# A change to a kernel

A Trainium2 kernel in raw Bass. Each change is traced through the code before it is run; then its result is given, and at the end why.

## The inputs

From the reference program:

~~~python
D_MODEL = 1024
BATCH = 1
SEQ = 256
DEPTH = 2
CTX_LEN = 256
GRID_W = 64
HEAD_DIM = 64
D_MIX = D_MODEL
SSD_WIDTH = 3 * D_MIX // 8
SSD_HEADS = SSD_WIDTH // HEAD_DIM
SSD_GROUPS = 2
SSD_STATE = 64
SSD_CHUNK = 128
HYENA_WIDTH = D_MIX // 4
HYENA_ORDER = 2
HYENA_BANDS = 16
HYENA_POS_DIM = 1 + 2 * HYENA_BANDS
HYENA_FILTER_HIDDEN = 64
MLSTM_WIDTH = D_MIX - SSD_WIDTH - HYENA_WIDTH
MLSTM_HEADS = MLSTM_WIDTH // HEAD_DIM
MLSTM_CHUNK = 128
SHORT_CONV = 3
N_GROUPS = 4
EXPERTS_PER_GROUP = 8
N_EXPERTS = N_GROUPS * EXPERTS_PER_GROUP
TOP_K_IN_GROUP = 2
EXPERT_HIDDEN = 256
N_MOD = 6
EPS = 1e-6
SSD_CONV_CH = SSD_WIDTH + 2 * SSD_GROUPS * SSD_STATE
IN_SIZES = (SSD_WIDTH, SSD_CONV_CH, 2 * SSD_HEADS, (HYENA_ORDER + 1) * HYENA_WIDTH,
            2 * MLSTM_WIDTH, MLSTM_WIDTH, MLSTM_WIDTH, 4 * MLSTM_HEADS)
IN_COLS = sum(IN_SIZES)
kernel_name = 'hybrid_ssd_hyena_mlstm_hmoe_dit'
~~~

The reference program's inputs, by name, type and shape:

~~~text
x: float32 [1, 256, 1024]
c: float32 [1, 1024]
ctx: float32 [1, 256, 1024]
c_ctx: float32 [1024]
w_mod: float32 [2, 1024, 6144]
b_mod: float32 [2, 6144]
norm1_w: float32 [2, 1024]
norm2_w: float32 [2, 1024]
w_in: float32 [2, 1024, 3364]
w_out: float32 [2, 1024, 1024]
ssd_conv_w: float32 [2, 3, 640]
ssd_conv_b: float32 [2, 640]
ssd_dt_bias: float32 [2, 2, 6]
ssd_a_log: float32 [2, 2, 6]
ssd_d: float32 [2, 6]
ssd_norm_w: float32 [2, 384]
hy_conv_w: float32 [2, 3, 768]
hy_conv_b: float32 [2, 768]
hy_pos_w1: float32 [2, 33, 64]
hy_pos_b1: float32 [2, 64]
hy_pos_w2: float32 [2, 64, 64]
hy_pos_b2: float32 [2, 64]
hy_pos_w3: float32 [2, 64, 1024]
hy_freq: float32 [2, 64]
hy_decay: float32 [2, 2, 2, 256]
hy_skip: float32 [2, 2, 256]
ml_conv_w: float32 [2, 3, 768]
ml_conv_b: float32 [2, 768]
ml_gate_b: float32 [2, 2, 2, 6]
ml_norm_w: float32 [2, 384]
grp_router_w: float32 [2, 1024, 4]
grp_router_b: float32 [2, 4]
exp_router_w: float32 [2, 1024, 32]
exp_router_b: float32 [2, 32]
moe_w_gate: float32 [2, 4, 8, 1024, 256]
moe_w_up: float32 [2, 4, 8, 1024, 256]
moe_w_down: float32 [2, 4, 8, 256, 1024]
final_norm_w: float32 [1024]
~~~

## The kernel

This version passes the check below. Parts that the changes do not touch are left out, as marked.

~~~python
from contextlib import ExitStack
import concourse.bass as bass
from concourse import mybir
import numpy as np
F32 = mybir.dt.float32
U32 = mybir.dt.uint32
I32 = mybir.dt.int32
BF16 = mybir.dt.bfloat16
ALU = mybir.AluOpType
ACT = mybir.ActivationFunctionType
AX = mybir.AxisListType
P = 128
D = 1024
KB = D // P
L = 256
DEPTH = 2
NT = 4
GRID_W = 64
ROWS = L // GRID_W
HD = 64
HEADS = 6
MIXW = HEADS * HD
# ... lines 23 to 38 left out
BANKS = 8
# ... lines 40 to 45 left out
ITEMS = EXPERTS + MORE_ITEMS
# ... lines 47 to 54 stand in the diff
BACK = (1, 0, 3, 2)
MIX_ORDER = ((0, 1, 3, 2), (3, 2))
# ... lines 57 to 72 stand in the diff
    def tick(self, sem, *names, by=1):
        self.count[sem] = self.count.get(sem, 0) + by
        for n in names:
            self.at[n] = (sem, self.count[sem])
        return by
    def due(self, name):
        assert self.first or name in self.at, name
        sem, value = self.at.get(name, ("dve_done", 1000))
        return self.sems[sem], value
def build(nc, A, out, at, first):
    tally = Tally(at, first)
    tick, due = tally.tick, tally.due
    with ExitStack() as ctx:
        def sb(name, cols, dt=F32):
            return ctx.enter_context(nc.sbuf_tensor(name, [P, cols], dt))
        def sem(name):
            tally.sems[name] = ctx.enter_context(nc.semaphore(name))
            return tally.sems[name]
        pe_done, act_done, dve_done = sem("pe_done"), sem("act_done"), sem("dve_done")
        cond_in = sem("cond_in")
        mod_bias_in, nw_in = sem("mod_bias_in"), [sem(f"nw{l}_in") for l in range(DEPTH)]
        dft_in = sem("dft_in")
        hidden_in, taps_in = ([sem(f"{n}{l}_in") for l in range(DEPTH)] for n in ("hidden", "taps"))
        consts_in, x_in, norm_in, out_written = sem("consts_in"), sem("x_in"), sem("norm_in"), sem("out_written")
        params_in = [sem(f"params{l}_in") for l in range(DEPTH)]
        slot_in = [sem(f"slot{s}_in") for s in range(MOE_SLOTS)]
        route_in = [sem(f"route{l}_in") for l in range(DEPTH)]
        rows_in = [sem(f"rows{b}_in") for b in range(4)]
# ... lines 101 to 106 stand in the diff
        more_rows_in = [sem(f"more_rows{l}_in") for l in range(DEPTH)]
        more_rows_out = [sem(f"more_rows{l}_out") for l in range(DEPTH)]
        more_weights = [sem(f"more_weights{l}_in") for l in range(DEPTH)]
# ... lines 110 to 112 left out
        ident = sb("ident", P)
        ident16 = sb("ident16", P, BF16)
        ones = sb("ones", P)
        mask16 = sb("mask16", 2 * P, BF16)
        keep = sb("keep", 4 * P)
# ... lines 118 to 126 left out
        pcol = sb("pcol", P)
# ... lines 128 to 133 stand in the diff
        wgr = sb("wgr", KB * 64)
# ... lines 135 to 143 left out
        modc = sb("modc", DEPTH * 6 * KB * 2)
        ab = sb("ab", 4 * KB * 2)
        grow = sb("grow", 2 * D)
        small = sb("small", 64)
        xbc = sb("xbc", 5 * 512)
        qkT = sb("qkT", 6 * 512)
        hyT = sb("hyT", 6 * 512)
# ... lines 151 to 155 left out
        xtok = sb("xtok", NT * 512)
        ktok = sb("ktok", NT * MIXW)
        ysum = sb("ysum", NT * MIXW)
        hsum = sb("hsum", NT * MIXW)
# ... lines 160 to 165 left out
        w3 = ktok[:, 0:1024]
# ... lines 167 to 173 stand in the diff
        dftn_v = dftn[:, :].rearrange("p (q t f) -> p q t f", q=2, t=2)
# ... lines 175 to 186 left out
        modc_v = modc[:, :].rearrange("p (l m k s) -> p l m k s", l=DEPTH, m=6, s=2)
        ab_v = ab[:, :].rearrange("p (n k s) -> p n k s", n=4, s=2)
        grow_v = grow[:, :].rearrange("p (s d) -> p s d", s=2)
# ... lines 190 to 205 left out
        U, SP, CUM, EX, ES, ND, MX, RL, RS = (big_v[:, r, :] for r in range(9))
        t1, t2, t3 = (ysum[:, 512 * r:512 * r + 512] for r in range(3))
# ... lines 208 to 214 left out
        nds_v = nds.rearrange("p (h c) -> p h c", h=HEADS)
        zt_v = ktok[:, 0:1024].rearrange("p (t n) -> p t n", t=2)
        yf_v = xtok[:, :].rearrange("p (b n) -> p b n", b=4)
        ht1, ht2 = hsum[:, 0:512], hsum[:, 512:1024]
        fin, squares, attended = hT[:, 1536:1920], hT[:, 1920:2304], hfilt[:, 2048:2560]
# ... lines 220 to 226 stand in the diff
        item_hot = hyT[:, 2 * NT * P:2 * NT * (P + 2 * ITEMS)].rearrange("p (n v i) -> p n v i", n=2 * NT, v=2)
# ... lines 228 to 412 left out
        def _(pe):
            def product(name):
                n = len(products)
                products.append(name)
                at[("bank", name)] = n % BANKS
                if n >= BANKS:
                    old = products[n - BANKS]
                    pe.wait_ge(*due(("read", old)))
                    if old[0] == "down":
                        pe.wait_ge(*due(("read left", old)))
                return banks[n % BANKS]
            def made(name, *also):
                return tick("pe_done", ("made", name), *also)
            def mm(o, a, b, s=True, e=True, **k):
                return nc.tensor.matmul(o, a, b, start=s, stop=e, **k)
# ... lines 428 to 490 left out
            for l in range(DEPTH):
# ... lines 492 to 529 left out
                def part_after():
                    i = chunks[0]
                    chunks[0] += 1
                    if 0 < i <= len(early):
                        for vector in vectors_after(early[i - 1:i]):
                            mod_vector(*vector)
                    if i < len(early):
                        modulation(*early[i])
# ... lines 538 to 606 left out
                def tokens(c):
# ... lines 608 to 612 left out
                    last.then_inc(pe_done, made(("xtok", l, c)))
# ... lines 614 to 618 left out
                    last.then_inc(pe_done, made(("ktok", l, c)))
                def scan_columns(c):
                    b = product(("cols", l, c))
                    pe.wait_ge(*due(("rows", l)))
# ... lines 623 to 632 stand in the diff
                gate_sums()
# ... lines 634 to 643 left out
                token_major("v", range(2))
# ... lines 645 to 665 stand in the diff
                    if c < t0:
# ... lines 667 to 677 left out
                    for g in range(2):
                        b = product(("cb", l, u, g))
                        mm(b[:, 0:P], xbc_v[64 * g:64 * g + 64, 3, ck], xbc_v[64 * g:64 * g + 64, 4, ck]).then_inc(pe_done, made(("cb", l, u, g)))
# ... lines 681 to 699 left out
                def outputs_of(u):
                    i, d, c = units[u]
                    ck = slice(c * P, (c + 1) * P)
                    if c >= t0:
# ... lines 704 to 715 left out
                        if i > 0:
                            b = product(("yi", l, u))
                            pe.wait_ge(*due(("state", l, u - 2)))
                            mm(b[:, 0:384], xbc_v[:, 4, ck], sst_v[:, d, :]).then_inc(pe_done, made(("yi", l, u)))
# ... lines 720 to 723 left out
                    if i < NT - 1:
                        b = product(("ss", l, u))
                        pe.wait_ge(*due(("prep", l, u)))
                        for g in range(2):
                            last = mm(b[64 * g:64 * g + 64, 192 * g:192 * g + 192], xtok_v[:, c, 384 + 64 * g:384 + 64 * g + 64],
# ... lines 729 to 734 stand in the diff
                                      ve_v[:, h, :])
                        last.then_inc(pe_done, made(("cs", l, u)))
                pe.wait_ge(*due(("g4", l)))
                pe.wait_ge(*due(("silu qk", l, 2)))
                weights_of(0)
                for u in range(len(units)):
# ... lines 741 to 748 stand in the diff
                    for part in mods_of_unit(l, u):
# ... lines 750 to 752 left out
                def gate_rows(n):
# ... lines 754 to 761 stand in the diff
                    for tile in (t,) if l or t < 2 else order[2:]:
                        pe.wait_ge(*due(("read", ("ymt", l, tile))))
# ... lines 764 to 769 left out
                    if q:
                        used = [("used", ("wout", l, q)) for q in range(4)] if (t, half) == (order[-1], 1) else []
                        last.then_inc(pe_done, made(("out", l, t, half), *used))
# ... lines 773 to 779 left out
                def router(t):
# ... lines 781 to 786 left out
                    for half in range(2):
# ... lines 788 to 791 left out
                        last.then_inc(pe_done, made(("h2 rows", l, t, half)))
# ... lines 793 to 796 left out
                mixed(order[0])
                for n, t in enumerate(order):
# ... lines 799 to 804 stand in the diff
                        mixed(order[1])
                        gate_rows(0)
                    b = product(("out", l, t, 1))
                    out_quarter(t, 1, 0, b)
# ... lines 809 to 817 stand in the diff
                ranks = product(("rank", l))
                pe.wait_ge(*due((f"route{l}_in",)))
# ... lines 820 to 919 left out
        def consumer(who, eng, sem_name):
            done = tally.sems[sem_name]
            def step(ins, *names):
                ins.then_inc(done, tick(sem_name, ("own", who), *names))
                eng.wait_ge(*due(("own", who)))
            def bank(name):
                return banks[at[("bank", name)]]
            def stage_end(l, stage):
                eng.drain().then_inc(done, tick(sem_name, ("end", who, l, stage)))
                for other in ("pe", "act", "dve"):
                    if other != who:
                        eng.wait_ge(*due(("end", other, l, stage)))
            return step, bank, stage_end
        @block.gpsimd
        def _(pool):
# ... lines 935 to 937 left out
            def scatter(src, at_):
                return nc.gpsimd.indirect_dma_start(pair_rows, bass.IndirectOffsetOnAxis(at_, 0), src, None,
# ... lines 940 to 945 stand in the diff
                        rows_out[t % 2], tick(f"rows{t % 2}_out", ("h2 written", l, t % 2), by=16))
# ... lines 947 to 986 left out
                pool.drain().then_inc(pool_done, tick("pool_done", ("pairs written", l)))
        @block.scalar
        def _(act):
            step, bank, stage_end = consumer("act", act, "act_done")
            def fn(o, i, f, *names, **k):
                step(nc.scalar.activation(o, i, f, **k), *names)
            act.wait_ge(*due(("cond_in",)))
            act.wait_ge(*due(("condp zero",)))
            act.wait_ge(*due(("small ones",)))
# ... lines 996 to 1004 stand in the diff
# ... lines 1005 to 1016 left out
            for l in range(DEPTH):
# ... lines 1018 to 1051 left out
                def part_after():
                    if chunks[0] < len(early):
                        mod_rows(*early[chunks[0]])
                    chunks[0] += 1
# ... lines 1056 to 1068 left out
                for blk in range(6):
                    a0 = n0 if blk < 3 else 0
                    act.wait_ge(*due(("conv", "qk", l, blk)))
# ... lines 1072 to 1087 stand in the diff
                    act.wait_ge(*due(("made", ("v", l, t))))
                    b = bank(("v", l, t))
                    fn(va_v[:, t, :, 0:HD], b[:, 0:384].rearrange("p (h c) -> p h c", h=HEADS), ACT.Copy,
                       ("read", ("v", l, t)))
                def scan_rows():
                    act.wait_ge(*due(("g4", l)))
                    fn(EX, U, ACT.Exp)
                    for c in range(NT):
                        fn(ES[:, c * P:(c + 1) * P], RS[:, c * P:(c + 1) * P], ACT.Exp, bias=small[:, 8 + c:9 + c])
                    fn(ND[64:128, :], MX[64:128, :], ACT.Exp, ("rows", l), scale=-1.0)
                def tokens(c):
                    act.wait_ge(*due(("made", ("xtok", l, c))))
                    b = bank(("xtok", l, c))
                    fn(xtok_v[:, c, :], b[:, :], ACT.Copy, ("read", ("xtok", l, c)))
                    act.wait_ge(*due(("made", ("ktok", l, c))))
                    b = bank(("ktok", l, c))
                    fn(ktok_v[:, c, :], b[:, 0:384], ACT.Copy, ("read", ("ktok", l, c)))
                def scan_columns(c):
                    act.wait_ge(*due(("made", ("cols", l, c))))
# ... lines 1107 to 1115 stand in the diff
                def o_rows(t):
# ... lines 1117 to 1144 stand in the diff
                    if c < t0:
# ... lines 1146 to 1157 left out
                def gated_squares(t):
                    act.wait_ge(*due(("gated", l, t)))
                    fn(squares, ys_v[:, t, :], ACT.Square, ("ssq", l, t), scale=(HD / MIXW) ** 0.5,
                       accum_out=mix_stats(t)[:, 6:7])
                def mix_root(t):
                    act.wait_ge(*due(("mix inverse", l, t)))
                    fn(mix_stats(t), mix_stats(t), ACT.Sqrt, ("mix rstd", l, t))
                def mixed(t):
# ... lines 1166 to 1177 left out
                order = MIX_ORDER[l]
                segments(0)
# ... lines 1180 to 1212 stand in the diff
                    act.wait_ge(*due(("x attended", l, t)))
# ... lines 1214 to 1219 stand in the diff
                    for k in range(4):
                        names = [("read", ("h2", l, t, 0)), ("h2T", l, t, "act")] if k == 3 else []
                        fn(hT_v[:, k, t * P:(t + 1) * P], b[:, k * P:(k + 1) * P], ACT.Identity, *names,
                           scale=ab_v[:, 2, k, s:s + 1], bias=ab_v[:, 3, k, s:s + 1])
                    for half in range(2):
# ... lines 1225 to 1233 stand in the diff
                fn(small[:, 28:32], small[:, 28:32], ACT.Exp, ("r4", l))
# ... lines 1235 to 1242 left out
                for j in range(items_now):
                    if j >= 2:
                        act.wait_ge(*due(("hid", l, j - 2)))
                    act.wait_ge(*due(("made", ("gate up", l, j))))
# ... lines 1247 to 1268 left out
        def _(dve):
            step, bank, stage_end = consumer("dve", dve, "dve_done")
            V = nc.vector
            def ts(o, a, s1, s2, op0, op1, *names):
                step(V.tensor_scalar(o, a, s1, s2, op0, op1) if op1 is not None else
                     V.tensor_scalar(o, a, s1, None, op0), *names)
            def tt(o, a, b, op, *names):
                step(V.tensor_tensor(o, a, b, op), *names)
            def stt(o, a, s, b, op0, op1, *names):
                step(V.scalar_tensor_tensor(o, a, s, b, op0, op1), *names)
            def copy(o, a, *names):
                step(V.tensor_copy(o, a), *names)
            MUL, ADD, SUB, MAX, MIN = ALU.mult, ALU.add, ALU.subtract, ALU.max, ALU.min
            step(V.memset(gcolp[:, :], 0.0), ("gcolp zero",))
            step(V.memset(condp[:, :], 0.0), ("condp zero",))
            step(V.memset(small[:, :], 1.0), ("small ones",))
            step(V.memset(wgr[:, :], 0.0), ("wgr zero",))
# ... lines 1286 to 1291 stand in the diff
            step(V.memset(cst[:, :], 0.0))
            step(V.memset(hT[:, :], 0.0))
            def mod_columns(l, m):
                dve.wait_ge(*due(("mod_bias_in",)))
                dve.wait_ge(*due(("made", ("modc", l, m))))
# ... lines 1297 to 1348 left out
            for l in range(DEPTH):
# ... lines 1350 to 1408 left out
                def part_after():
                    i = chunks[0]
                    chunks[0] += 1
                    if 0 < i <= len(early):
                        for vector in vectors_after(early[i - 1:i]):
                            mod_columns(*vector)
# ... lines 1415 to 1457 left out
                dve.wait_ge(*due(("made", ("gate sums", l))))
# ... lines 1459 to 1462 left out
                sp_in, na = t3, U
                ts(sp_in, b[:, :], gcolp[:, 0:1], tcol[:, 3:4], ADD, MUL, ("read", ("gates", l, 0)))
                stt(na, sp_in, -1.0, sp_in, MUL, MIN, ("g1", l))
                s_, m_ = slice(0, 64), slice(64, 128)
                dve.wait_ge(*due(("made", ("gates", l, 1))))
                b = bank(("gates", l, 1))
# ... lines 1469 to 1486 stand in the diff
                        part_after()
# ... lines 1488 to 1531 stand in the diff
                for m in range(2):
                    copy(last_ex[64 * m:64 * m + 32, :], EX[64 * m:64 * m + 32, P - 1::P])
# ... lines 1534 to 1536 left out
                units = [(i, d, i if d == 0 else BACK[i]) for i in range(NT) for d in range(2)]
# ... lines 1538 to 1557 left out
                def prep(u):
                    i, d, c = units[u]
                    if u:
                        pi, pd, pc = units[u - 1]
                        if pi < NT - 1:
# ... lines 1563 to 1568 stand in the diff
                    tt(xde.rearrange("p (h c) -> p h c", h=HEADS), xd3, col(c, 1, 32 * d, 6, HD), MUL)
                    tt(ve_v, va_v[:, c, :, :], col(c, 1, 64 + 32 * d, 6, 65), MUL, ("prep", l, u))
                def combine(u):
                    i, d, c = units[u]
                    if c >= t0:
# ... lines 1574 to 1602 left out
                        step(V.reciprocal(den, den))
                        den3 = den.unsqueeze(2).broadcast_to([P, HEADS, HD])
# ... lines 1605 to 1615 stand in the diff
                            r, n = slice(64 * g, 64 * g + 64), slice(192 * g, 192 * g + 192)
# ... lines 1617 to 1636 left out
                def gated(t):
                    y = ys_v[:, t, :]
                    dve.wait_ge(*due(("read", ("z", l, t))))
                    tt(fin.rearrange("p (h c) -> p h c", h=HEADS), xtok_v[:, t, 0:384].rearrange("p (h c) -> p h c", h=HEADS),
                       ssdd[:, :].unsqueeze(2).broadcast_to([P, HEADS, HD]), MUL)
                    tt(y, y, fin, ADD)
                    tt(y, y, z_v[:, t, :], MUL, ("gated", l, t))
                def head_squares(t):
                    h3 = hs_v[:, t, :].rearrange("p (h c) -> p h c", h=HEADS)
                    mu = small[:, 54:60]
                    step(V.tensor_reduce(mu, h3, AX.X, ADD))
                    ts(mu, mu, 1.0 / HD, None, MUL, None)
                    tt(h3, h3, mu.unsqueeze(2).broadcast_to([P, HEADS, HD]), SUB)
                    tt(fin, hs_v[:, t, :], hs_v[:, t, :], MUL)
                    step(V.tensor_reduce(mix_stats(t)[:, 0:6], fin.rearrange("p (h c) -> p h c", h=HEADS), AX.X, ADD))
                def mix_inverse(t):
                    dve.wait_ge(*due(("ssq", l, t)))
                    ts(mix_stats(t), mix_stats(t), 1.0 / HD, EPS, MUL, ADD)
                    step(V.reciprocal(mix_stats(t), mix_stats(t)), ("mix inverse", l, t))
                def normed(t):
                    dve.wait_ge(*due(("mix rstd", l, t)))
                    dve.wait_ge(*due(("read", ("o", l, t))))
                    ts(ys_v[:, t, :], ys_v[:, t, :], mix_stats(t)[:, 6:7], None, MUL, None, ("ssd out", l, t))
# ... lines 1660 to 1672 stand in the diff
                    if u < last_unit:
                        scores(u + 1)
                    if l == 0 and u == 5:
# ... lines 1676 to 1694 stand in the diff
                            mod_columns(*vector)
# ... lines 1696 to 1708 stand in the diff
                def area(a, n, ta, tb):
# ... lines 1710 to 1749 left out
                order = MIX_ORDER[l]
                for n, t in enumerate(order):
                    for half in range(2):
                        cs_ = slice(512 * half, 512 * half + 512)
# ... lines 1754 to 1760 stand in the diff
                    dve.wait_ge(*due(("ss", l, 2, t)))
                    ts(small[:, 4 + t:5 + t], small[:, t:t + 1], 1.0 / D, EPS, MUL, ADD)
# ... lines 1763 to 1860 left out
                for j in range(items_now):
# ... lines 1862 to 1868 left out
                    if j + 1 < items_now:
# ... lines 1870 to 1877 stand in the diff
                        dve.wait_ge(*due(("made", ("down", l, j - 2))))
# ... lines 1879 to 1918 left out
    keep = np.ones((P, 4, P), f4)
# ... lines 1920 to 1972 left out
~~~

## The check

Each version is built for the chip and then run in the instruction-level simulator with its race detector on. The run must end, and the outputs must be finite and agree with the reference within bounds. A version can fail by a data race, a semaphore race, a deadlock, NaN or inf, wrong values, a read of memory that it has not written, or a refusal by the build. The simulator fills memory that was never written with NaN and refuses most reads of bytes that still belong to an earlier tile.

## Change 1, to the kernel above

~~~diff
--- before.py
+++ after.py
@@ -47,8 +47,9 @@
 EXTRA = (1, 0)
 AHEAD = 3
 FILTER_ITEMS = (8, 10, 12, 15, 17)
-INPROJ_MODS = 10
-UNIT_MODS_FROM = (0, 3)
+INPROJ_MODS = 9
+LAST_MOD_UNIT = 6
+MOD_BUFFER = {0: 0, 1: 1, 3: 0, 4: 1, 2: 0, 5: 1}
 NOWHERE = 4096.0
 BLOCK_MAGIC = 1.5 * 2.0 ** 29
 MORE_PRODUCTS, MORE_DVE = 4, 6
@@ -57,16 +58,19 @@
 MOD_SLOTS = 6 * D // 256
 MOD_FIRST = range(2 * D // 256)
 def mods_during(l):
-    own = [(l, n) for n in range(MOD_FIRST.stop, MOD_SLOTS)]
-    return own + ([(l + 1, n) for n in MOD_FIRST] if l + 1 < DEPTH else [])
+    parts = [(l, n) for n in range(12, 20)]
+    parts += [(l + 1, n) for n in MOD_FIRST] if l + 1 < DEPTH else []
+    return parts + [(l, n) for n in range(8, 12)] + [(l, n) for n in range(20, 24)]
 def mods_of_inproj(l):
     return mods_during(l)[:INPROJ_MODS]
 def mods_of_unit(l, u):
     rest = mods_during(l)[INPROJ_MODS:]
-    n = 2 * (u - UNIT_MODS_FROM[l])
-    return rest[n:n + 2] if n >= 0 else []
+    if u > LAST_MOD_UNIT:
+        return []
+    end = max(0, len(rest) - 2 * (LAST_MOD_UNIT - u))
+    return rest[max(0, end - 2) if u else 0:end]
 def vectors_after(parts):
-    return [(l, n // 4) for l, n in parts if n % 4 == 3]
+    return [(l, n // 4) for l, n in parts if n % 4 == 3 and n // 4 not in (2, 5)]
 class Tally:
     def __init__(self, at, first):
         self.at, self.first, self.count, self.sems = at, first, {}, {}
@@ -101,6 +105,7 @@
         rows_out = [sem(f"rows{b}_out") for b in range(2)]
         pairs_in = [sem(f"pairs{t}_in") for t in range(NT)]
         pool_done = sem("pool_done")
+        gate_bias_in = [[sem(f"gate_bias{l}{n}_in") for n in range(2)] for l in range(DEPTH)]
         more_pe = [sem(f"more_pe{l}") for l in range(DEPTH)]
         more_act = [sem(f"more_act{l}") for l in range(DEPTH)]
         more_dve = [sem(f"more_dve{l}") for l in range(DEPTH)]
@@ -128,6 +133,7 @@
         cond = sb("cond", 2 * KB)
         condp = sb("condp", 32 * KB)
         four = sb("four", 2)
+        gate_four = sb("gate_four", 2)
         bmod = sb("bmod", DEPTH * 6 * KB)
         nw = sb("nw", 2 * KB)
         gcolp = sb("gcolp", 4)
@@ -167,7 +173,7 @@
         cols, dcb = hyT[:, 1024:1024 + NT * 4 * P], hfilt[:, 2048:2048 + NT * P]
         wv = big[:, 0:2 * 4 * 384]
         def modrow(m):
-            return grow[:, m % 2 * D:m % 2 * D + D]
+            return grow[:, MOD_BUFFER[m] * D:MOD_BUFFER[m] * D + D]
         mask_v = mask16[:, :].rearrange("p (d s) -> p d s", d=2)
         dftc_v = dftc[:, :].rearrange("p (t f) -> p t f", t=2)
         dfts_v = dfts[:, :].rearrange("p (t f) -> p t f", t=2)
@@ -220,7 +226,7 @@
         chosen_v = ysum[:, 1088:1088 + NT * EXPERTS].rearrange("p (t e) -> p t e", t=NT)
         decays = hfilt[:, 1024:1024 + 4 * HYW]
         final_w = ktok[:, 0:D]
-        diag_v = ((hyT[:, D:2 * D], hyT[:, 2 * D:3 * D]), (hsum[:, 0:D], ysum[:, 0:D]))
+        gate_v = (hyT[:, D:3 * D].rearrange("p (s d) -> p s d", s=2), grow_v)
         tri, iota = hfilt[:, 0:P], hfilt[:, P:2 * P]
         items, pair_no = hfilt[:, 2 * P:2 * P + ITEMS], hfilt[:, 2 * P + ITEMS:2 * P + ITEMS + 2 * NT]
         slot_hot = hyT[:, 0:2 * NT * P].rearrange("p (n s) -> p n s", n=2 * NT)
@@ -623,10 +629,10 @@
                     for q, r in enumerate((EX, ES, ND, RS)):
                         last = nc.tensor.transpose(b[:, q * P:(q + 1) * P], r[:, c * P:(c + 1) * P], ident[:, :])
                     last.then_inc(pe_done, made(("cols", l, c)))
-                    if c == NT - 1:
-                        b = product(("dcb", l))
-                        pe.wait_ge(*due(("diag", l)))
-                        mm(b[:, :], ones[:, :], MX).then_inc(pe_done, made(("dcb", l)))
+                def decay_columns():
+                    b = product(("dcb", l))
+                    pe.wait_ge(*due(("diag", l)))
+                    mm(b[:, :], ones[:, :], MX).then_inc(pe_done, made(("dcb", l)))
                 for q in range(3):
                     channel_major("hy", 6, q, lambda blk: n0)
                 hyena_tokens(0)
@@ -645,21 +651,20 @@
                 hyena_back(1)
                 if l == 0:
                     token_major("v", range(2, NT))
-                    part_after()
                     for n in range(2 * NT):
                         if n < NT:
                             tokens(n)
                         else:
                             scan_columns(n - NT)
+                        if n == 2 * NT - 1:
+                            decay_columns()
                         token_major("zo"[n // NT], (n % NT,))
                 else:
-                    for n in range(2):
-                        token_major("v", (2 + n,))
-                        tokens(2 * n)
-                        tokens(2 * n + 1)
-                    part_after()
+                    for c in range(2):
+                        tokens(c)
                     for c in range(NT):
                         scan_columns(c)
+                    decay_columns()
                 units = [(i, d, i if d == 0 else BACK[i]) for i in range(NT) for d in range(2)]
                 def weights_of(u):
                     i, d, c = units[u]
@@ -729,6 +734,7 @@
                                       xde[:, 192 * g:192 * g + 192])
                         last.then_inc(pe_done, made(("ss", l, u)))
                         b = product(("cs", l, u))
+                        pe.wait_ge(*due(("read", ("ktok", l, c))))
                         for h in range(HEADS):
                             j, q = h % 2, h // 2
                             last = mm(b[64 * j:64 * j + 64, h * 65:h * 65 + 65], ktok_v[:, c, h * HD:(h + 1) * HD],
@@ -741,8 +747,17 @@
                     if u + 1 < len(units):
                         weights_of(u + 1)
                     outputs_of(u)
-                    if l and u < 4:
-                        token_major("zo"[u // 2], (t0 + u % 2,))
+                    if (l, u) == (1, 0):
+                        token_major("v", (2, 3))
+                    if (l, u) == (1, 1):
+                        tokens(2)
+                        tokens(3)
+                        token_major("z", (2,))
+                    if (l, u) == (1, 2):
+                        token_major("z", (3,))
+                        token_major("o", (2,))
+                    if (l, u) == (1, 3):
+                        token_major("o", (3,))
                     if u:
                         for vector in vectors_after(mods_of_unit(l, u - 1)):
                             mod_vector(*vector)
@@ -754,8 +769,9 @@
                     for s in streams:
                         for q in range(2):
                             b = product(("grow", l, n, s, q))
-                            pe.wait_ge(*due(("gdiag", l, n, s)))
-                            mm(b[:, :], ones[:, :], diag_v[n][s][:, 512 * q:512 * q + 512]).then_inc(pe_done, made(("grow", l, n, s, q)))
+                            pe.wait_ge(*due(("gate bias", l, n)))
+                            mm(b[:, :], gate_four[:, 1 - s:2 - s].broadcast_to([P, P]),
+                               modrow(3 * n + 2)[:, 512 * q:512 * q + 512]).then_inc(pe_done, made(("grow", l, n, s, q)))
                 order = MIX_ORDER[l]
                 def out_quarter(t, half, q, b):
                     pe.wait_ge(*due(("load", ("wout", l, 2 * half + q))))
@@ -799,6 +815,9 @@
                     b = product(("out", l, t, 0))
                     for q in range(2):
                         out_quarter(t, 0, q, b)
+                    if (l, n) == (0, 1):
+                        mixed(order[2])
+                        mixed(order[3])
                     if n:
                         normed_columns(order[n - 1])
                     elif l == 0:
@@ -809,9 +828,6 @@
                     if n:
                         router(order[n - 1])
                     out_quarter(t, 1, 1, b)
-                    if (l, n) == (0, 1):
-                        mixed(order[2])
-                        mixed(order[3])
                     if (l, n) == (1, 0):
                         gate_rows(0)
                         mixed(order[1])
@@ -940,6 +956,11 @@
                                                     bounds_check=MOST_PAIRS - 1, oob_is_err=False)
             for l in range(DEPTH):
                 t0 = 0 if l == 0 else 2
+                for n in range(2):
+                    m = 3 * n + 2
+                    pool.wait_ge(*due(("modrow", l, 4 * m + 3)))
+                    pool.dma_start(modrow(m)[2:3, :], A["b_mod"][l:l + 1, m * D:(m + 1) * D]).then_inc(
+                        gate_bias_in[l][n], tick(f"gate_bias{l}{n}_in", ("gate bias", l, n), by=16))
                 for t in MIX_ORDER[l]:
                     pool.wait_ge(*due(("h2 staged", l, t)))
                     pool.dma_start(h2_rows[t * P:(t + 1) * P, :], xn_v[:, t, :]).then_inc(
@@ -996,9 +1017,11 @@
             fn(condp_v[:, :, 0:2], cond_v[:, :, :], ACT.Silu, ("cond",))
             def mod_rows(l, n):
                 act.wait_ge(*due(("made", ("mod", l, n))))
-                if n % 4 == 0 and (l, n) not in ((0, 0), (0, 4)):
-                    old = 6 * l + n // 4 - 2
-                    act.wait_ge(*due(("made", ("modc", old // 6, old % 6))))
+                m = n // 4
+                if n % 4 == 0 and (l, m) not in ((0, 0), (0, 1), (1, 3), (1, 4)):
+                    old = {(0, 3): (0, 0), (0, 4): (0, 1), (1, 0): (0, 3), (1, 1): (0, 4), (0, 2): (1, 0), (0, 5): (1, 1),
+                           (1, 2): (1, 3), (1, 5): (1, 4)}[l, m]
+                    act.wait_ge(*due(("made", ("modc", *old))))
                 fn(modrow(n // 4)[:, 256 * (n % 4):256 * (n % 4) + 256], bank(("mod", l, n))[:, 0:256], ACT.Copy,
                    ("read", ("mod", l, n)), ("modrow", l, n))
             def filter_step(l, n):
@@ -1072,16 +1095,16 @@
                     fn(qk_v[:, blk, a0:512], qk_v[:, blk, a0:512], ACT.Silu, ("silu qk", l, blk))
                     if blk % 2:
                         part_after()
+                    if blk == 1:
+                        act.wait_ge(*due(("g1", l)))
+                        fn(gcolp[:, 3:4], gcolp[:, 2:3], ACT.Exp, ("acoef", l))
+                        fn(t1, U, ACT.Exp, ("g2", l))
+                        fn(t2, t1, ACT.Ln, ("g3", l), bias=1.0)
                 filter_input(1)
                 for blk in range(5):
                     a0 = n0 if blk == 4 else 0
                     act.wait_ge(*due(("conv", "xbc", l, blk)))
                     fn(xbc_v[:, blk, a0:], xbc_v[:, blk, a0:], ACT.Silu, ("xbc done", l))
-                    if blk == 0:
-                        act.wait_ge(*due(("g1", l)))
-                        fn(t1, U, ACT.Exp, ("g2", l))
-                        fn(t2, t1, ACT.Ln, ("g3", l), bias=1.0)
-                        fn(gcolp[:, 3:4], gcolp[:, 2:3], ACT.Exp, ("acoef", l))
                     if blk % 2:
                         part_after()
                 def v_rows(t):
@@ -1107,9 +1130,9 @@
                     act.wait_ge(*due(("hy z", l, 2)))
                     b = bank(("cols", l, c))
                     fn(cols_v[:, c, :, :], b[:, :], ACT.Copy, ("read", ("cols", l, c)))
-                    if c == NT - 1:
-                        act.wait_ge(*due(("made", ("dcb", l))))
-                        fn(dcb[:, :], bank(("dcb", l))[:, :], ACT.Copy, ("read", ("dcb", l)))
+                def decay_columns():
+                    act.wait_ge(*due(("made", ("dcb", l))))
+                    fn(dcb[:, :], bank(("dcb", l))[:, :], ACT.Copy, ("read", ("dcb", l)))
                 def z_rows(t):
                     act.wait_ge(*due(("made", ("z", l, t))))
                     fn(z_v[:, t, :], bank(("z", l, t))[:, 0:384], ACT.Silu, ("read", ("z", l, t)))
@@ -1117,28 +1140,26 @@
                     act.wait_ge(*due(("made", ("o", l, t))))
                     fn(o_v[:, t, :], bank(("o", l, t))[:, 0:384], ACT.Sigmoid, ("read", ("o", l, t)))
                 part_after()
+                scan_rows()
                 for t in range(2):
                     v_rows(t)
                 if l == 0:
                     for t in range(2, NT):
                         v_rows(t)
-                    part_after()
-                    scan_rows()
                     for n in range(2 * NT):
                         if n < NT:
                             tokens(n)
                         else:
                             scan_columns(n - NT)
+                        if n == 2 * NT - 1:
+                            decay_columns()
                         (z_rows, o_rows)[n // NT](n % NT)
                 else:
-                    for n in range(2):
-                        v_rows(2 + n)
-                        tokens(2 * n)
-                        tokens(2 * n + 1)
-                    part_after()
-                    scan_rows()
+                    for c in range(2):
+                        tokens(c)
                     for c in range(NT):
                         scan_columns(c)
+                    decay_columns()
                 units = [(i, d, i if d == 0 else BACK[i]) for i in range(NT) for d in range(2)]
                 def segments(u):
                     i, d, c = units[u]
@@ -1180,33 +1201,49 @@
                 for u in range(len(units)):
                     if u + 1 < len(units):
                         segments(u + 1)
-                    if l and u < 4:
-                        (z_rows, o_rows)[u // 2](t0 + u % 2)
-                    if l == 0 and u in (5, 6):
-                        gated_squares(u - 5)
+                    if (l, u) == (1, 0):
+                        v_rows(2)
+                        v_rows(3)
+                    if (l, u) == (1, 1):
+                        tokens(2)
+                        tokens(3)
+                        z_rows(2)
+                    if (l, u) == (1, 2):
+                        z_rows(3)
+                        o_rows(2)
+                    if (l, u) == (1, 3):
+                        o_rows(3)
+                    if (l, u) == (0, 5):
+                        gated_squares(0)
+                    if (l, u) == (0, 6):
+                        mix_root(0)
+                        gated_squares(1)
                     for part in mods_of_unit(l, u):
                         mod_rows(*part)
-                    if l == 0 and u == 6:
-                        mix_root(0)
-                        mix_root(1)
-                gated_squares(3)
-                mix_root(3)
+                if l == 0:
+                    mix_root(1)
+                else:
+                    gated_squares(3)
+                    mix_root(3)
                 def gate_rows(n):
                     for s in streams:
                         for q in range(2):
                             act.wait_ge(*due(("made", ("grow", l, n, s, q))))
                             b = bank(("grow", l, n, s, q))
-                            fn(grow_v[:, s, :].rearrange("p (j k) -> p k j", k=KB)[:, 4 * q:4 * q + 4, :], b[:, :].rearrange(
-                                "p (k j) -> p k j", k=4), ACT.Copy, ("read", ("grow", l, n, s, q)), ("grow in", l, n, s))
+                            fn(gate_v[n][:, s, 512 * q:512 * q + 512], b[:, :], ACT.Copy, ("read", ("grow", l, n, s, q)),
+                               ("grow in", l, n, s))
                 mixed(order[0])
                 if l == 0:
                     mixed(order[1])
+                    act.wait_ge(*due(("combined", l, len(units) - 1)))
                     gate_rows(0)
-                    gated_squares(2)
-                    mix_root(2)
+                    for t in order[2:]:
+                        gated_squares(t)
+                        mix_root(t)
                 else:
                     gated_squares(2)
                     mix_root(2)
+                    act.wait_ge(*due(("combined", l, len(units) - 1)))
                     gate_rows(0)
                     mixed(order[1])
                 for t in order:
@@ -1214,6 +1251,9 @@
                     fn(xn_v[:, t, :], x_v[:, t, :], ACT.Square, ("ss", l, 2, t), accum_out=small[:, t:t + 1])
                     act.wait_ge(*due(("rinv", l, 2, t)))
                     fn(small[:, 4 + t:5 + t], small[:, 4 + t:5 + t], ACT.Sqrt, ("rstd", l, 2, t))
+                    if (l, t) == (0, order[0]):
+                        mixed(order[2])
+                        mixed(order[3])
                     act.wait_ge(*due(("ab", l, 1)))
                     act.wait_ge(*due(("made", ("h2", l, t, 0))))
                     b, s = bank(("h2", l, t, 0)), 1 if t < 2 else 0
@@ -1225,9 +1265,6 @@
                         act.wait_ge(*due(("made", ("h2 rows", l, t, half))))
                         fn(xn_v[:, t, 512 * half:512 * half + 512], bank(("h2 rows", l, t, half))[:, :], ACT.Copy,
                            ("read", ("h2 rows", l, t, half)), ("h2 staged", l, t))
-                    if (l, t) == (0, order[0]):
-                        mixed(order[2])
-                        mixed(order[3])
                 act.wait_ge(*due(("r1", l)))
                 fn(small[:, 12:28], small[:, 12:28], ACT.Exp, ("r2", l))
                 act.wait_ge(*due(("r3", l)))
@@ -1286,6 +1323,7 @@
             step(V.memset(ones[:, :], 1.0))
             dve.wait_ge(*due(("cond_in",)))
             step(V.tensor_reduce(four[:, :], ident[:, :].rearrange("p (g c) -> p c g", g=4)[:, 0:2, :], AX.X, ADD), ("four",))
+            tt(gate_four[:, :], four[:, :], ident[:, 2:3].broadcast_to([P, 2]), ADD, ("gate four",))
             copy(ident16[:, :], ident[:, :])
             step(V.memset(vaug[:, :], 1.0))
             step(V.memset(sst[:, :], 0.0))
@@ -1469,18 +1507,64 @@
                 ts(RS[m_, :], b[m_, :], gcolp[m_, 1:2], None, ADD, None, ("read", ("gates", l, 1)))
                 conv("qk", 1, qk_v, 44, 62, 6, t0 // 2)
                 part_after()
+                def softplus_rows():
+                    dve.wait_ge(*due(("g3", l)))
+                    dve.wait_ge(*due(("acoef", l)))
+                    ts(SP, t1, 1.0, None, ADD, None)
+                    stt(U, SP, -1.0, t1, ADD, SUB)
+                    step(V.reciprocal(SP, SP))
+                    tt(U, U, SP, MUL)
+                    tt(t2, t2, U, SUB)
+                    stt(SP, sp_in, 0.0, t2, MAX, ADD)
+                    stt(t1, SP, -1.0, gcolp[:, 3:4].broadcast_to([P, 512]), MUL, MUL)
+                def cumulative_rows():
+                    for m in range(2):
+                        f, r = slice(64 * m, 64 * m + 32), slice(64 * m + 32, 64 * m + 64)
+                        step(V.tensor_tensor_scan(CUM[f, :], keep[f, :], t1[f, :], 0.0, MUL, ADD))
+                        step(V.tensor_tensor_scan(CUM[r, ::-1], keep[r, ::-1], t1[r, ::-1], 0.0, MUL, ADD))
+                    copy(RL[s_, :], CUM[s_, :])
+                    ts(RS[s_, :], CUM[s_, :], -1.0, None, MUL, None)
+                    copy(ND[s_, :], SP[s_, :])
+                    tt(RS[m_, :], RS[m_, :], CUM[m_, :], SUB)
+                def running_maxima():
+                    step(V.memset(t2[m_, :], 0.0))
+                    copy(t2[64:96, P::P], CUM[64:96, P - 1:511:P])
+                    for a, z in ((127, 128), (511, 0), (383, 384)):
+                        copy(t2[96:128, a:a + 1], CUM[96:128, z:z + 1])
+                    step(V.tensor_tensor_scan(MX[64:96, :], t2[64:96, :], RS[64:96, :], 0.0, ADD, MAX))
+                    step(V.tensor_tensor_scan(MX[96:128, 255::-1], t2[96:128, 255::-1], RS[96:128, 255::-1], 0.0, ADD, MAX))
+                    step(V.tensor_tensor_scan(MX[96:128, 511:255:-1], t2[96:128, 511:255:-1], RS[96:128, 511:255:-1],
+                                              MX[96:128, 0:1], ADD, MAX))
+                    ts(RL[m_, :], MX[m_, :], -1.0, None, MUL, None)
+                def scan_exponents():
+                    mc = small[:, 36:40]
+                    step(V.memset(mc[m_, :], 0.0))
+                    tt(mc[64:96, 1:4], CUM[64:96, P - 1:511:P], MX[64:96, P - 1:511:P], ADD)
+                    for c, z in ((0, 128), (3, 0), (2, 384)):
+                        tt(mc[96:128, c:c + 1], CUM[96:128, z:z + 1], MX[96:128, z:z + 1], ADD)
+                    copy(U[s_, :], CUM[s_, :])
+                    for c in range(NT):
+                        ts(U[m_, c * P:(c + 1) * P], RL[m_, c * P:(c + 1) * P], mc[m_, c:c + 1], None, ADD, None)
+                    for m in range(2):
+                        copy(small[64 * m:64 * m + 32, 8:12], RL[64 * m:64 * m + 32, P - 1::P])
+                        copy(small[64 * m + 32:64 * m + 64, 8:12], RL[64 * m + 32:64 * m + 64, 0::P])
+                    tt(MX[m_, :], MX[m_, :], CUM[m_, :], ADD, ("g4", l))
                 filtered(0)
                 for blk in range(2, 4):
                     conv("qk", blk, qk_v, 44, 62, 6, t0 // 2 if blk < 3 else 0)
                 part_after()
+                softplus_rows()
                 gated_filter(0)
+                cumulative_rows()
                 for blk in range(4, 6):
                     conv("qk", blk, qk_v, 44, 62, 6, 0)
                 part_after()
+                running_maxima()
                 for blk in range(2):
                     conv("xbc", blk, xbc_v, 0, 15, 5, 0)
                 part_after()
                 filtered(1)
+                scan_exponents()
                 for blk in range(2, 5):
                     conv("xbc", blk, xbc_v, 0, 15, 5, t0 // 2 if blk == 4 else 0)
                     if blk > 2:
@@ -1488,44 +1572,6 @@
                 for blk in range(3, 6):
                     dve.wait_ge(*due(("silu qk", l, blk)))
                     ts(qk_v[:, blk, :], qk_v[:, blk, :], HD ** -0.5, None, MUL, None, ("k done", l))
-                dve.wait_ge(*due(("g3", l)))
-                dve.wait_ge(*due(("acoef", l)))
-                ts(SP, t1, 1.0, None, ADD, None)
-                stt(U, SP, -1.0, t1, ADD, SUB)
-                step(V.reciprocal(SP, SP))
-                tt(U, U, SP, MUL)
-                tt(t2, t2, U, SUB)
-                stt(SP, sp_in, 0.0, t2, MAX, ADD)
-                stt(t1, SP, -1.0, gcolp[:, 3:4].broadcast_to([P, 512]), MUL, MUL)
-                for m in range(2):
-                    f, r = slice(64 * m, 64 * m + 32), slice(64 * m + 32, 64 * m + 64)
-                    step(V.tensor_tensor_scan(CUM[f, :], keep[f, :], t1[f, :], 0.0, MUL, ADD))
-                    step(V.tensor_tensor_scan(CUM[r, ::-1], keep[r, ::-1], t1[r, ::-1], 0.0, MUL, ADD))
-                copy(RL[s_, :], CUM[s_, :])
-                ts(RS[s_, :], CUM[s_, :], -1.0, None, MUL, None)
-                copy(ND[s_, :], SP[s_, :])
-                tt(RS[m_, :], RS[m_, :], CUM[m_, :], SUB)
-                step(V.memset(t2[m_, :], 0.0))
-                copy(t2[64:96, P::P], CUM[64:96, P - 1:511:P])
-                for a, z in ((127, 128), (511, 0), (383, 384)):
-                    copy(t2[96:128, a:a + 1], CUM[96:128, z:z + 1])
-                step(V.tensor_tensor_scan(MX[64:96, :], t2[64:96, :], RS[64:96, :], 0.0, ADD, MAX))
-                step(V.tensor_tensor_scan(MX[96:128, 255::-1], t2[96:128, 255::-1], RS[96:128, 255::-1], 0.0, ADD, MAX))
-                step(V.tensor_tensor_scan(MX[96:128, 511:255:-1], t2[96:128, 511:255:-1], RS[96:128, 511:255:-1],
-                                          MX[96:128, 0:1], ADD, MAX))
-                ts(RL[m_, :], MX[m_, :], -1.0, None, MUL, None)
-                mc = small[:, 36:40]
-                step(V.memset(mc[m_, :], 0.0))
-                tt(mc[64:96, 1:4], CUM[64:96, P - 1:511:P], MX[64:96, P - 1:511:P], ADD)
-                for c, z in ((0, 128), (3, 0), (2, 384)):
-                    tt(mc[96:128, c:c + 1], CUM[96:128, z:z + 1], MX[96:128, z:z + 1], ADD)
-                copy(U[s_, :], CUM[s_, :])
-                for c in range(NT):
-                    ts(U[m_, c * P:(c + 1) * P], RL[m_, c * P:(c + 1) * P], mc[m_, c:c + 1], None, ADD, None)
-                for m in range(2):
-                    copy(small[64 * m:64 * m + 32, 8:12], RL[64 * m:64 * m + 32, P - 1::P])
-                    copy(small[64 * m + 32:64 * m + 64, 8:12], RL[64 * m + 32:64 * m + 64, 0::P])
-                tt(MX[m_, :], MX[m_, :], CUM[m_, :], ADD, ("g4", l))
                 gated_filter(1)
                 dve.wait_ge(*due(("rows", l)))
                 last_ex = small[:, 48:52]
@@ -1563,6 +1609,10 @@
                             dve.wait_ge(*due(("made", ("cs", l, u - 1))))
                         elif pc >= t0:
                             dve.wait_ge(*due(("made", ("ys", l, u - 1))))
+                    for name in ("v", "xtok"):
+                        dve.wait_ge(*due(("read", (name, l, c))))
+                    if u == 0:
+                        dve.wait_ge(*due(("read", ("cols", l, NT - 1))))
                     x3 = xtok_v[:, c, 0:384].rearrange("p (h c) -> p h c", h=HEADS)
                     xd3 = xdt.rearrange("p (h c) -> p h c", h=HEADS)
                     tt(xd3, x3, col(c, 2, 32 * d, 6, HD), MUL)
@@ -1605,11 +1655,13 @@
                         h3 = hs_v[:, c, :].rearrange("p (h c) -> p h c", h=HEADS)
                         if ("h", c) in written:
                             tt(nds_v[:, :, 0:HD], nds_v[:, :, 0:HD], den3, MUL)
-                            tt(h3, h3, nds_v[:, :, 0:HD], ADD)
+                            tt(h3, h3, nds_v[:, :, 0:HD], ADD, ("combined", l, u))
                         else:
-                            tt(h3, nds_v[:, :, 0:HD], den3, MUL)
+                            tt(h3, nds_v[:, :, 0:HD], den3, MUL, ("combined", l, u))
                         written.add(("h", c))
                     if i < NT - 1:
+                        if i:
+                            dve.wait_ge(*due(("read", ("dcb", l))))
                         dve.wait_ge(*due(("made", ("ss", l, u))))
                         b = bank(("ss", l, u))
                         for g in range(2):
@@ -1660,13 +1712,7 @@
                     h3 = hs_v[:, t, :].rearrange("p (h c) -> p h c", h=HEADS)
                     tt(h3, h3, mix_stats(t)[:, 0:6].unsqueeze(2).broadcast_to([P, HEADS, HD]), MUL)
                     tt(hs_v[:, t, :], hs_v[:, t, :], o_v[:, t, :], MUL, ("ml out", l, t))
-                def gate_diagonals(n):
-                    for s in streams:
-                        tt(diag_v[n][s].rearrange("p (k j) -> p k j", k=KB),
-                           ident[:, :].unsqueeze(1).broadcast_to([P, KB, P]),
-                           modc_v[:, l, 3 * n + 2, :, 1 - s:2 - s].broadcast_to([P, KB, P]), MUL, ("gdiag", l, n, s))
                 scores(0)
-                dve.wait_ge(*due(("read", ("dcb", l))))
                 last_unit = len(units) - 1
                 for u in range(len(units)):
                     prep(u)
@@ -1676,19 +1722,17 @@
                         gated(0)
                         head_squares(0)
                     if l == 0 and u == 6:
+                        mix_inverse(0)
                         gated(1)
                         head_squares(1)
-                        mix_inverse(0)
+                        normed(0)
+                    if l == 0 and u == last_unit:
                         mix_inverse(1)
-                    if u == last_unit:
-                        if l == 0:
-                            normed(0)
-                            normed(1)
+                    if l and u == last_unit:
                         gated(3)
                         head_squares(3)
                         mix_inverse(3)
-                        if l:
-                            normed(3)
+                        normed(3)
                     combine(u)
                     if u:
                         for vector in vectors_after(mods_of_unit(l, u - 1)):
@@ -1696,13 +1740,15 @@
                 for vector in vectors_after(mods_of_unit(l, u)):
                     mod_columns(*vector)
                 if l == 0:
-                    gate_diagonals(0)
-                    normed(3)
+                    normed(1)
+                    gated(3)
+                    head_squares(3)
+                    mix_inverse(3)
                 gated(2)
                 head_squares(2)
                 mix_inverse(2)
-                if l:
-                    gate_diagonals(0)
+                if l == 0:
+                    normed(3)
                 normed(2)
                 R = ysum[:, 0:144].rearrange("p (t n) -> p t n", t=NT)
                 scr = ysum[:, 256:1024]
@@ -1754,7 +1800,7 @@
                         dve.wait_ge(*due(("made", ("out", l, t, half))))
                         b = bank(("out", l, t, half))
                         dve.wait_ge(*due(("grow in", l, 0, t // 2)))
-                        tt(attended, b[:, :], grow_v[:, t // 2, cs_], MUL, ("read", ("out", l, t, half)))
+                        tt(attended, b[:, :], gate_v[0][:, t // 2, cs_], MUL, ("read", ("out", l, t, half)))
                         tt(x_v[:, t, cs_], x_v[:, t, cs_], attended, ADD, *([("x attended", l, t)] if half else []))
                     if n:
                         logits(order[n - 1])
@@ -1870,8 +1916,6 @@
                         rows_columns(j + 1)
                     if j:
                         right_half(j - 1)
-                    if j == 3:
-                        gate_diagonals(1)
                     if j == 5:
                         flag = dve.value_load(more_flag[0:1, :], min_val=0, max_val=MORE_ITEMS)
                     if j >= 2:
~~~

### Trace

1. The hunks in order.
- Constants: `INPROJ_MODS` 10→9, new `mods_during` order, right-aligned `mods_of_unit`. `vectors_after` drops vectors 2 and 5, and `MOD_BUFFER` chooses the half of `grow`.
- Four `gate_bias` semaphores and `gate_four` [P,2] are added. `diag_v` is replaced by `gate_v` = (`hyT[:, D:3*D]`, `grow_v`).
- PE: `decay_columns` is split out. Layer 1's v, tokens, z and o for tiles 2 and 3 move into units 0–3, a `ktok` wait is added before "cs", gate rows become a product of `gate_four` and `modrow`, and `mixed(order[2:])` moves earlier.
- Pool: a bias row is DMAed into `modrow(m)[2:3]`.
- ACT: a new reuse table, softplus and `scan_rows` earlier, the same token moves, and "combined" waits.
- DVE: the scan is cut into four helpers and moved up. Waits appear in `prep` and `combine`, `gate_diagonals` goes, and the norm order changes.

2. Mod schedule. Layer 0 has 8+8+4+4 = 24 parts. Inproj takes (0,12..19),(1,0), leaving 15. Unit 6 has end 15, slice 13:15; unit 3 has 7:9; unit 1 has 3:5; unit 0 has end 3 and takes 0:3. All 15 are covered once. Layer 1 has 16, leaving 7: unit 6 5:7, unit 4 1:3, unit 3 0:1, units 0–2 empty. No part is lost.

3. `part_after` counts. PE and ACT each lose one call per branch, and one early part is gone. The passing code needed ten ACT calls for ten parts, so nine remain for nine. Vectors 3 and 4 finish at early indexes 3 and 7, served at i=4 and i=8, the same indexes as vectors 2 and 3 before. DVE loses no call.

4. Reuse of `grow` halves. (0,8) goes to half 0 and waits for modc (1,0). Parts (1,1..3) run in unit 0 and PE makes that vector in unit 1; (0,8) is index 7, unit 3. (0,20) is index 11, unit 5, and waits for modc (1,1), whose parts end in unit 2 and which PE makes in unit 3. (1,0) waits on (0,3), (1,4) on (0,4), both made in inproj. In layer 1, (1,8) waits on (1,3) and (1,20) on (1,4). Layer 1's first fills of each half carry no wait; the last readers are layer 0's gate uses of `grow_v`. The passing code also first filled half 0 with part (1,8) at that point, under a wait for modc (1,0) that says nothing of those reads, so the ordering lies in left-out lines, probably `stage_end`.

5. Gate value. `four` is 1 on partitions with p%32 equal to its column. `gate_four` adds ident's column 2, so partition 2 is also 1. Does row 2 hold only the bias? `condp` is zero beyond columns 0:2 of each 32, so row 2 of the product is zero, and the DMA replaces it with `b_mod[l, m*D:(m+1)*D]`. The all-P broadcast of the stationary column puts the sum on every partition. Column `1 - s` matches the old `modc_v[..., 1 - s]`. The old write permuted k,j into d=j*8+k, so both forms give plain channel order if modc is cut with that stride; that cut is left out.

6. Ordering of the bias. Pool waits `("modrow", l, 4*m+3)`, 11 then 23; ACT's own-step waits cover the three earlier quarters. PE waits `("gate bias", l, n)` at 16 on a semaphore with a single DMA, so all 16 completions are needed. As the Trainium skill's DMA page states, only the full count means the data landed. Does PE wait for "gate four"? Not by name, but its waits on `dve_done` for much later counts cover that early step. `ident` is read after `cond_in`, as for `four`.

7. `gate_v[0]` is exactly `cols`, hyT 1024:3072. DVE reads `cols` up to the last combine; ACT waits `("combined", l, 7)` first. Unit 7 is (3,1,2), c=2≥t0 in both layers, so the name exists, and i=3 skips the state branch. The removed diagonals used the same bytes.

8. `gate_v[1]` overwrites its own source: s=1 lands on modrow(5). With streams 0 then 1, s=0 writes half 0 (vector 2, already consumed). For s=1, q=0 overwrites columns 0:512 after its product is made, and q=1 reads 512:1024. This is clean in that order. `streams` is left out; the order 1, 0 would break it, while tile order (0,1,...) suggests 0 first.

9. Scan move. ACT takes g1 after qk block 1; DVE issued g1 before conv qk 1. DVE waits g3 and acoef after conv qk 3, so there is no cycle. t1 and t2 now live across `gated_filter(0)`, whose scratch is left out. `scan_rows` now precedes `v_rows(0)` on ACT: can g4 depend on a product behind v? g4 follows `filtered(1)`, and PE issues v directly before `hyena_back(1)`, which consumes filtered(1). Its inputs therefore precede v, and g4 is reachable.

10. Does the late layer-1 v find U, SP and EX over its weights? U was already written at g1 before any v product in the passing code, so row 0 cannot hold live v weights. The base of `big_v` is not shown.

11. Layer-1 units: c runs 0,1,1,0,2,3,3,2. Tiles 2 and 3 are first needed at unit 4. v comes at unit 0 and tokens at unit 1, in the same order on PE and ACT. `prep` waits the reads of v and xtok, and PE waits `ktok` before cs. Cols are covered by `("read", ("cols", l, NT - 1))` at u=0. The old dcb wait stood after `scores(0)`, so scores never rested on it. For i=0 the dcb wait is skipped; the state must be replaced there anyway, since layer 1 starts on layer 0's state. The deciding lines are left out.

12. Layer-0 norms. DVE u=5 gated(0) → ACT ssq(0) → DVE u=6 mix_inverse(0) → ACT u=6 root(0) → normed(0). ACT then squares 1, DVE inverts it at u=7, ACT roots it after the loop, and normed(1) follows. PE mixed(1) and gate_rows(0) need only that; ACT then squares 3, roots 3, squares 2. DVE gives gated(3), inverse 3, gated(2), inverse 2, normed 3, normed 2. No cycle.

13. PE at n=1: after out(0,0) come yst1, ymt1, four grow, out(0,1), then out(1,0), which reuses out(0,0)'s bank. It waits for its read by DVE, reached after normed(2), which needs no later PE work. ACT reads mixed 3 and 2 before h2, matching PE. The ymT buffers are left out.

14. Weighing. No printed line gives a certain failure. The riskiest new access is ACT's gate write over `cols`, closed by `("combined", l, len(units) - 1)`; next is the bias row, closed by `("gate bias", l, n)`. Residual doubt is the hidden scratch of `gated_filter(0)`, ymT and `streams`. The forecast is a pass.

Verdict before the run: it passes the check (chance of passing: 75 in 100).

### Result

The version passed the check. It also gave the right result on a Trainium2 chip.

## Why change 1 passed

A near version failed with a semaphore race:

~~~text
SemaphoreRace: PE (I-2520) waits for semaphore $139 gate_bias0_in >= 16, which can be met by Pool (I-7069) (incremented it to 16) and also by Pool (I-7071) (incremented it to 32): on hardware the wait may pass after either.
~~~

From that version to this one:

~~~diff
--- before.py
+++ after.py
@@ -106,5 +106,5 @@
         pairs_in = [sem(f"pairs{t}_in") for t in range(NT)]
         pool_done = sem("pool_done")
-        gate_bias_in = [sem(f"gate_bias{l}_in") for l in range(DEPTH)]
+        gate_bias_in = [[sem(f"gate_bias{l}{n}_in") for n in range(2)] for l in range(DEPTH)]
         more_pe = [sem(f"more_pe{l}") for l in range(DEPTH)]
         more_act = [sem(f"more_act{l}") for l in range(DEPTH)]
@@ -663,5 +663,5 @@
                     for c in range(2):
                         tokens(c)
-                    for c in range(2):
+                    for c in range(NT):
                         scan_columns(c)
                     decay_columns()
@@ -753,6 +753,4 @@
                         tokens(2)
                         tokens(3)
-                        scan_columns(2)
-                        scan_columns(3)
                         token_major("z", (2,))
                     if (l, u) == (1, 2):
@@ -963,5 +961,5 @@
                     pool.wait_ge(*due(("modrow", l, 4 * m + 3)))
                     pool.dma_start(modrow(m)[2:3, :], A["b_mod"][l:l + 1, m * D:(m + 1) * D]).then_inc(
-                        gate_bias_in[l], tick(f"gate_bias{l}_in", ("gate bias", l, n), by=16))
+                        gate_bias_in[l][n], tick(f"gate_bias{l}{n}_in", ("gate bias", l, n), by=16))
                 for t in MIX_ORDER[l]:
                     pool.wait_ge(*due(("h2 staged", l, t)))
@@ -1160,5 +1158,5 @@
                     for c in range(2):
                         tokens(c)
-                    for c in range(2):
+                    for c in range(NT):
                         scan_columns(c)
                     decay_columns()
@@ -1210,6 +1208,4 @@
                         tokens(2)
                         tokens(3)
-                        scan_columns(2)
-                        scan_columns(3)
                         z_rows(2)
                     if (l, u) == (1, 2):
@@ -1614,6 +1610,8 @@
                         elif pc >= t0:
                             dve.wait_ge(*due(("made", ("ys", l, u - 1))))
-                    for name in ("v", "xtok", "cols"):
+                    for name in ("v", "xtok"):
                         dve.wait_ge(*due(("read", (name, l, c))))
+                    if u == 0:
+                        dve.wait_ge(*due(("read", ("cols", l, NT - 1))))
                     x3 = xtok_v[:, c, 0:384].rearrange("p (h c) -> p h c", h=HEADS)
                     xd3 = xdt.rearrange("p (h c) -> p h c", h=HEADS)
~~~

The new gate rows are the easiest place to break. PE reads `modrow(3 * n + 2)` after Pool has put `b_mod` into partition 2 of that buffer, so PE's wait must not be met by another transfer's increments. Here it does: `gate_bias_in[l][n]` gives each layer and each n its own semaphore. Only one DMA increments it, and `pe.wait_ge(*due(("gate bias", l, n)))` asks for 16.

The near version had one semaphore per layer, `gate_bias_in[l]`, ticked twice. The message shows PE I-2520 waiting for `gate_bias0_in >= 16`, which Pool I-7069 (to 16) and Pool I-7071 (to 32) could both meet. Between the two DMAs Pool waits only for `("modrow", l, 4 * m + 3)`, an ACT step, so nothing holds the second back until PE has passed its wait for the first, or until the first has landed.

The rule comes from the message. The Trainium skill's DMA page gives the hardware reason: a DMA's engines finish independently, so with two in flight on one semaphore, increments of the later can fill the count of the earlier. The near diff also moves `scan_columns` and the "cols" wait. The message does not concern those lines, and whether they would fail alone is not run.

The trace in hindsight. The forecast was right, and step 6 decided it: "a semaphore with a single DMA, so all 16 completions are needed". That is the property the near version lacked. The trace did not ask what one shared semaphore would do.

Step 1 is false in "Layer 1's v, tokens, z and o for tiles 2 and 3 move into units 0–3": z and o already ran there under `if l and u < 4`. Only z shifts, from units 0 and 1 to 1 and 2. Step 9 is false for t2: `softplus_rows` reads t2 for the last time before `gated_filter(0)`, and `running_maxima` fills it anew, so of the two only t1 lives across that call.

These counts hold on recount: 15 and 7 remaining parts, and units 3 and 5 for (0,8) and (0,20).

Steps 4, 8, 9, 10, 11 and 13 rested partly on left-out lines. The pass settles for the simulator the doubts about `streams`, `gated_filter(0)` scratch and ymT.

To carry over. When a change adds several DMAs whose completions are waited for separately, check that each wait's semaphore cannot also be raised to its value by a later DMA that nothing orders behind that wait or behind the completions that the wait counts.
